# A change to a kernel

A Trainium2 kernel in Tile for eight cores. Each change is traced through the code before it is run; then its result is given, and at the end why.

## The inputs

From the reference program:

~~~python
D_MODEL = 1024
BATCH = 1
SEQ = 512
DEPTH = 1
SSM_HEADS = 16
SSM_HEAD_DIM = 64
SSM_D_INNER = SSM_HEADS * SSM_HEAD_DIM
SSM_GROUPS = 2
SSM_STATE = 128
SSM_CONV_DIM = SSM_D_INNER + 2 * SSM_GROUPS * SSM_STATE
GDN_HEADS = 8
GDN_HEAD_K = 128
GDN_HEAD_V = 128
GDN_K_DIM = GDN_HEADS * GDN_HEAD_K
GDN_V_DIM = GDN_HEADS * GDN_HEAD_V
GDN_QKV_DIM = 2 * GDN_K_DIM + GDN_V_DIM
CONV_K = 4
CHUNK = 64
FFN_HIDDEN = -(-8 * D_MODEL // (3 * 256)) * 256
EPS = 1e-6
IN_SPLIT_SIZES = (SSM_D_INNER, SSM_CONV_DIM, SSM_HEADS,
                  GDN_QKV_DIM, GDN_V_DIM, GDN_HEADS, GDN_HEADS,
                  D_MODEL, D_MODEL)
IN_DIM = sum(IN_SPLIT_SIZES)
IN_SPLIT_IDX = tuple(int(i) for i in np.cumsum(IN_SPLIT_SIZES)[:-1])
kernel_name = "hybrid_ssd_gdn_gated_merge_block"
_first_inputs = setup_float32
_narrow_inputs = setup_float32
~~~

## The kernel

This version passes the check below. Parts that the changes do not touch are left out, as marked.

~~~python
from concourse import mybir, bass
from concourse.alu_op_type import AluOpType as A
from concourse.replica_groups import PhysicalAddress, get_dma_mask_from_physical, logical_to_physical_core_id
F = mybir.ActivationFunctionType
BF = mybir.dt.bfloat16
F32 = mybir.dt.float32
SYNC = mybir.DependencyInfo(mybir.DependencyClass.Sync, mybir.DependencyReason.DATA)
NOSYNC = mybir.DependencyInfo(mybir.DependencyClass.NoSync, mybir.DependencyReason.SCHED_ONLY)
C_ZS, C_XS, C_B, C_C, C_DT = 0, 1024, 2048, 2304, 2560
C_Q, C_K, C_V = 2576, 3600, 4624
C_ZG, C_A, C_BETA = 5648, 6672, 6680
C_GS, C_GG = 6688, 7712
EPS = 1e-6
def input_shard_spec():
    ax = ("core_a", "core_b", "hbm")
    return {
        "ssm_dt_bias": (None, ax),
        "ssm_a_log": (None, ax),
        "ssm_d": (None, ax),
        "gdn_a_log": (None, ax),
        "gdn_dt_bias": (None, ax),
    }
def kernel(tc, ins, outs):
    nc = tc.nc
    V, S, PE, G = nc.vector, nc.scalar, nc.tensor, nc.gpsimd
    pid = nc.partition_id()
    grp = pid // 4
    out = outs[0]
    def nosync(after, before):
        tc.add_manual_dep(after.ins, before.ins.name, NOSYNC, reason="act table phase")
    with tc.sbuf_pool(name="sb", bufs=1) as sb, tc.psum_pool(name="ps", bufs=1) as ps:
        _n = [0]
        def T(shape, dt=BF, name=None, tag=None, bufs=1):
            _n[0] += 1
            if tag:
                return sb.tile(shape, dt, name=name or f"t{_n[0]}", tag=tag, bufs=bufs)
            return sb.tile(shape, dt, name=name or f"t{_n[0]}")
        def TB(shape, dt=BF, name=None):
            return T(shape, dt, name, tag="two_k", bufs=24)
        def TT(shape=(128, 512), dt=BF):
            return T(list(shape), dt, tag="tmp", bufs=5)
        def P(tag, shape, dt=F32, bufs=2):
            _n[0] += 1
            return ps.tile(shape, dt, name=f"p{_n[0]}", tag=tag, bufs=bufs)
# ... lines 45 to 50 left out
        HS = [128, 128, 96]
        actR = [T([HS[t], 8, 64], name=f"actR{t}") for t in range(3)]
        bcx = nc.dram_tensor("bcx", [8, 64, 512], BF, kind="Internal").ap()
        shared = [bcx] + [t[:] for t in (gsR, ggR, ysR, ygR, x2t, rall, *actR)]
        with tc.collective(replica_groups=[list(range(8))], shared_outs=shared, sems=15) as cc:
            def a2a(dst, src, sem):
                inc = cc.remote_dma_broadcast_einops(dst[:], src[:], remote_sem=cc.sems[sem], rearrange="R p S f -> S p R f")
                cc.wait_inc(cc.sems[sem], inc, acquire=[dst[:]])
            def ag(dst, src, sem, pat):
                inc = cc.remote_dma_broadcast_einops(dst[:], src[:], remote_sem=cc.sems[sem], repeat=pat)
                cc.wait_inc(cc.sems[sem], inc, acquire=[dst[:]])
            ident = T([128, 128], name="ident")
            ones = T([128, 128], name="ones")
            V.memset(ones[:], 1.0)
            G.affine_select(out=ident[:], in_=ones[:], pattern=[[1, 128]], compare_op=A.is_equal, fill=0.0,
                            base=0, channel_multiplier=-1)
            epsc = T([128, 2], F32, name="epsc")
            V.memset(epsc[:, 0:1], EPS)
            V.memset(epsc[:, 1:2], 128.0 * EPS * EPS)
            half = T([128, 4], F32, name="half")
            V.memset(half[:], 0.5)
            xt = [TB([128, 1024], name=f"x{c}") for c in range(4)]
            for c in range(4):
                nc.sync.dma_start(out=xt[c][:], in_=ins["x"][0, 128 * c:128 * (c + 1), :])
            nrow = T([8, 128], name="nrow")
            G.dma_start(out=nrow[:], in_=ins["norm_mix_w"][0].rearrange("(k p) -> k p", p=128))
            grow = T([4, 3, 128], name="grow")
            G.dma_start(out=grow[:], in_=ins["gdn_conv_w"][0].rearrange("t (b c) -> t b c", b=3)[:, :, bass.ds(pid * 128, 128)])
            scw, scb = ins["ssm_conv_w"][0], ins["ssm_conv_b"]
            brow = T([5, 128], name="brow")
            for h in range(2):
                G.dma_start(out=brow[0:4, h * 64:(h + 1) * 64], in_=scw[:, bass.ds(pid * 64 + 1024, 64)])
                G.dma_start(out=brow[4:5, h * 64:(h + 1) * 64], in_=scb[:, bass.ds(pid * 64 + 1024, 64)])
            win = ins["w_in"][0].rearrange("(k p) c -> p k c", p=128)
            w = {}
            def wload(nm, off):
                w[nm] = TB([128, 8, 128], name="w_" + nm)
                nc.sync.dma_start(out=w[nm][:], in_=win[:, :, bass.ds(off, 128)])
            wload("k", pid * 128 + C_K)
            wab = T([128, 8, 4], name="wab")
            nc.sync.dma_start(out=wab[:, :, 0:2], in_=win[:, :, bass.ds(pid * 2 + C_DT, 2)])
            nc.sync.dma_start(out=wab[:, :, 2:3], in_=win[:, :, bass.ds(pid + C_A, 1)])
            nc.sync.dma_start(out=wab[:, :, 3:4], in_=win[:, :, bass.ds(pid + C_BETA, 1)])
            bias4 = T([128, 3], name="bias4")
            alog = T([128, 3], name="alog")
            dcol = T([128, 1], name="dcol")
            nc.sync.dma_start(out=bias4[:, 0:2], in_=ins["ssm_dt_bias"][0:1, :].to_broadcast([128, 2]))
            nc.sync.dma_start(out=bias4[:, 2:3], in_=ins["gdn_dt_bias"][0:1, :].to_broadcast([128, 1]))
            nc.sync.dma_start(out=alog[:, 0:2], in_=ins["ssm_a_log"][0:1, :].to_broadcast([128, 2]))
            nc.sync.dma_start(out=alog[:, 2:3], in_=ins["gdn_a_log"][0:1, :].to_broadcast([128, 1]))
            w["bc"] = TB([128, 8, 64], name="w_bc")
            nc.sync.dma_start(out=w["bc"][:], in_=win[:, :, bass.ds(pid * 64 + C_B, 64)])
            wload("q", pid * 128 + C_Q)
            wload("v", pid * 128 + C_V)
            srow = T([5, 128], name="srow")
            G.dma_start(out=srow[0:4, :], in_=scw[:, bass.ds(pid * 128, 128)])
            G.dma_start(out=srow[4:5, :], in_=scb[:, bass.ds(pid * 128, 128)])
            wload("xs", pid * 128 + C_XS)
            wload("zs", pid * 128 + C_ZS)
            wload("zg", pid * 128 + C_ZG)
            lrow = T([17, 128], name="lrow")
            nc.sync.dma_start(out=lrow[0:8], in_=ins["norm_ffn_w"][0].rearrange("(k p) -> k p", p=128))
            nc.sync.dma_start(out=lrow[8:16], in_=ins["ssm_norm_w"][0].rearrange("(k p) -> k p", p=128))
            nc.sync.dma_start(out=lrow[16:17], in_=ins["gdn_norm_w"][:, :])
            wload("gs", pid * 128 + C_GS)
            nc.sync.dma_start(out=dcol[0:64, :], in_=ins["ssm_d"][:, 0:1].to_broadcast([64, 1]))
            nc.sync.dma_start(out=dcol[64:128, :], in_=ins["ssm_d"][:, 1:2].to_broadcast([64, 1]))
            wload("gg", pid * 128 + C_GG)
            xo = TB([128, 1024], name="xo")
            nc.sync.dma_start(out=xo[0:64], in_=ins["x"][0, bass.ds(pid * 64, 64), :])
            fwb = T([128, 256], name="fwb")
            for c in range(4):
                nc.sync.dma_start(out=fwb[c * 32:(c + 1) * 32, :],
                                  in_=ins["final_norm_w"][c * 256:(c + 1) * 256].unsqueeze(0).to_broadcast([32, 256]))
            bulk = []
            def bload(deep=4, **kw):
                d = nc.sync.dma_start(**kw)
                if len(bulk) >= deep:
                    tc.add_manual_dep(d.ins, bulk[-deep].ins.name, SYNC, reason="bound the queue ahead of the exchanges")
                bulk.append(d)
                return d
            wps, wpg, wo = (T([128, 8, 1024], name=n) for n in ("wps", "wpg", "wo"))
            for t, key in ((wps, "w_proj_ssm"), (wpg, "w_proj_gdn"), (wo, "w_out")):
                src = ins[key][0].rearrange("(k p) c -> p k c", p=128)
                for k in range(8):
                    bload(out=t[:, k], in_=src[:, k])
            wf = T([128, 8, 2, 352], name="wf")
            fsrc = ins["w_ffn_in"][0].rearrange("(k p) c -> p k c", p=128)
            for k in range(0, 8, 4):
                wfl2 = bload(out=wf[:, k:k + 4, 0, :], in_=fsrc[:, k:k + 4, bass.ds(pid * 352, 352)])
                wfl = bload(out=wf[:, k:k + 4, 1, :], in_=fsrc[:, k:k + 4, bass.ds(pid * 352 + 2816, 352)])
            tri = T([128, 128], name="tri")
            G.affine_select(out=tri[:], in_=ones[:], pattern=[[1, 128]], compare_op=A.is_ge, fill=0.0,
                            base=0, channel_multiplier=-1)
            neg = T([128, 128], name="neg")
            V.memset(neg[:], 0.0)
            G.affine_select(out=neg[:], in_=neg[:], pattern=[[1, 128]], compare_op=A.is_ge, fill=-1e30,
                            base=0, channel_multiplier=-1)
            lmask = []
            for l in range(7):
                b = 1 << l
                m = T([128, 128], name=f"lm{l}")
                mv = m[:].rearrange("p (n h r) -> p n h r", h=2, r=b)
                V.memset(m[:], 0.0)
                V.memset(mv[:, :, 1, :], -1.0)
                nb = 128 // (2 * b)
                G.affine_select(out=m[:], in_=m[:], pattern=[[-2 * b, nb], [0, 2 * b]], compare_op=A.is_ge, fill=0.0,
                                base=0, channel_multiplier=1)
                G.affine_select(out=m[:], in_=m[:], pattern=[[2 * b, nb], [0, 2 * b]], compare_op=A.is_ge, fill=0.0,
                                base=b - 1, channel_multiplier=-1)
                lmask.append(m)
            Pb, M = [None], [None]
            for l in range(1, 7):
                MP = TB([128, 2, 4, 128], name=f"MP{l}")
                G.memset(MP[:, 1], 0.0)
                Pb.append(MP[:, 1])
                M.append(MP[:, 0])
            ub = [T([128, 515], name=f"u{i}") for i in range(2)]
            ubc = T([128, 259], name="ubc")
            V.memset(ubc[0:64, 0:3], 0.0)
            for t in ub:
                V.memset(t[:, 0:3], 0.0)
            S.preload_act_table_set("natural_log_exp_and_others")
            def nv(i):
                return i.rearrange("p a b -> p (a b)")
            ss = T([128, 5], F32, name="ss")
            lnr, rst = T([128, 4], F32), T([128, 4], F32)
            junkA, junkV = TB([128, 1024]), TB([128, 1024])
            cols = T([128, 64], F32, name="cols")
            hT = T([128, 8, 512], name="hT")
            CW = {"q": 8, "k": 12, "v": 16, "bc": 20, "xs": 26}
            diag, hlast = {}, []
            def mkdiag(nm, eng):
                diag[nm] = T([128, 4, 128], name="dg_" + nm)
                for j in range(4):
                    cw = cols[:, CW[nm] + j:CW[nm] + j + 1]
                    if eng is V:
                        di = V.tensor_scalar(diag[nm][:, j, :], in0=ident[:], scalar1=cw, scalar2=None, op0=A.mult)
                        if hlast:
                            nosync(di, hlast[0])
                    else:
                        G.tensor_scalar(diag[nm][:, j, :], in0=ident[:], scalar1=cw, scalar2=1.0, op0=A.mult, op1=A.mult)
            def sqA(src, o):
                S.activation(junkA[:, 0:src.shape[1]], src, F.Square, accum_out=o)
            def sqV(src, o):
                V.scalar_tensor_tensor(junkV[:, 0:src.shape[1]], in0=src, scalar=1.0, in1=src, op0=A.mult, op1=A.mult, accum_out=o)
            def proj1(pm, nm, k):
                PE.matmul(pm[:], lhsT=w[nm][:, k, :], rhs=hT[:, k, :], start=(k == 0), stop=(k == 7))
            ENG = mybir.EngineType
            with tc.manual_schedule(engines={ENG.PE, ENG.DVE, ENG.Activation}):
                pwm = P("mm", [128, 512])
                def warm(n):
                    for _ in range(n):
                        PE.matmul(pwm[:], lhsT=xt[0][:, 0:128], rhs=xt[0][:, 0:512], start=True, stop=True)
                pts_ = [P("cA" if i < 2 else "cB", [128, 2, 4, 128], BF) for i in range(4)]
                pc = P("ms", [128, 64], BF)
                for c in range(4):
                    warm((2, 2, 1, 0)[c])
                    for k in range(8):
                        PE.transpose(pts_[k // 2][:, k % 2, c, :], xt[c][:, k * 128:(k + 1) * 128], ident[:])
                    if c == 2:
                        PE.transpose(pc[:, 0:8], nrow[:], ident[0:8, 0:8])
                warm(1)
                for b in range(3):
                    PE.transpose(pc[:, 8 + 4 * b:12 + 4 * b], grow[:, b, :], ident[0:4, 0:4])
                sqA(xt[0][:], ss[:, 0:1])
                sqA(xt[1][:], ss[:, 1:2])
                sqA(xt[3][:, 0:512], ss[:, 3:4])
                sqV(xt[2][:], ss[:, 2:3])
                V.tensor_copy(cols[:, 0:8], pc[:, 0:8])
                sqV(xt[3][:, 512:1024], ss[:, 4:5])
                V.tensor_tensor(ss[:, 3:4], ss[:, 3:4], ss[:, 4:5], op=A.add)
                pab = P("ms", [128, 4, 4])
                pmk = P("mm", [128, 512])
                def abproj(k):
                    for c in range(4):
                        PE.matmul(pab[:, c, :], lhsT=hT[:, k, c * 128:(c + 1) * 128], rhs=wab[:, k, :],
                                  start=(k == 0 and c == 0), stop=(k == 7), skip_group_check=True)
                rbf = T([128, 4], name="rbf")
                Rr = T([128, 512], name="Rr")
                for k in range(8):
                    src = nv(pts_[k // 2][:, k % 2])
                    if k % 2:
                        S.activation(hT[:, k, :], src, F.Copy, scale=cols[:, k:k + 1])
                    else:
                        hv = V.tensor_scalar(hT[:, k, :], in0=src, scalar1=cols[:, k:k + 1], scalar2=None, op0=A.mult)
                    if k == 1:
                        S.activation(lnr[:], ss[:, 0:4], F.Ln, scale=1.0 / 1024, bias=epsc[:, 0:1])
                        S.activation(rst[:], lnr[:], F.Exp, scale=-0.5)
                        V.tensor_copy(rbf[:], rst[:])
                    proj1(pmk, "k", k)
                    if k == 3:
                        pR = P("cA", [128, 4, 128])
                        for c in range(4):
                            PE.matmul(pR[:, c, :], lhsT=rbf[:, c:c + 1].to_broadcast([128, 128]), rhs=ident[:], start=True, stop=True)
                    if k >= 4:
                        abproj(k - 4)
                S.copy(Rr[:], nv(pR[:]))
                for k in range(4, 8):
                    abproj(k)
                PE.transpose(pc[:, 20:25], brow[:], ident[0:5, 0:5])
                V.tensor_copy(cols[:, 8:25], pc[:, 8:25])
                mkdiag("k", V)
                hlast.append(hv)
                ea = T([128, 3], F32)
                S.activation(ea[:], alog[:], F.Exp)
            man = tc.manual_schedule(engines={ENG.PE})
            man.__enter__()
            fillq = []
            def fill(n=1):
                for _ in range(n):
                    if fillq:
                        fillq.pop(0)()
            st = {}
            def f_proj(nm, post):
                def f(k):
                    if k == 0:
                        st[nm] = P("mm", [128, 512])
                    proj1(st[nm], nm, k)
                    if k == 7 and post is not None:
                        post(st[nm])
                return [lambda k=k: f(k) for k in range(8)]
            def f_conv(i, nm, post):
                def f(j):
                    if j == 0:
                        st["c" + nm] = P("ms" if nm == "k" else "mm", [128, 512])
                    PE.matmul(st["c" + nm][:], lhsT=diag[nm][:, j, :], rhs=ub[i][:, j:j + 512], start=(j == 0), stop=(j == 3))
                    if j == 3:
                        post(st["c" + nm])
                return [lambda j=j: f(j) for j in range(4)]
            def ucopy(i, pm, eng):
                return V.tensor_tensor(ub[i][:, 3:515], pm[:], Rr[:], op=A.mult)
            u4 = T([128, 4, 4], F32)
            V.tensor_tensor(u4[:], pab[:], rst[:].unsqueeze(2).to_broadcast([128, 4, 4]), op=A.mult)
            V.tensor_tensor(u4[:, :, 0:3], u4[:, :, 0:3], bias4[:].unsqueeze(1).to_broadcast([128, 4, 3]), op=A.add)
            u4i = V.tensor_scalar(u4[:, :, 3], in0=u4[:, :, 3], scalar1=-1.0, scalar2=None, op0=A.mult)
            nosync(ucopy(0, pmk, V), u4i)
            mkdiag("bc", V)
            mkdiag("q", G)
            bch = T([128, 1], F32)
            nosync(V.tensor_scalar(bch[:], in0=cols[:, 24:25], scalar1=0.5, scalar2=None, op0=A.mult), hv)
            pbc = P("mm", [128, 256])
            def bcproj(k):
                for hf in range(2):
                    PE.matmul(pbc[hf * 64:(hf + 1) * 64], lhsT=w["bc"][:, k, :], rhs=hT[:, k, hf * 256:(hf + 1) * 256],
                              start=(k == 0), stop=(k == 7), skip_group_check=True)
            for k in range(6):
                bcproj(k)
            ab3, en3, l3, sp3 = (T([128, 4, 4], F32) for _ in range(4))
            S.activation(ab3[:], u4[:], F.Abs)
            S.activation(en3[:], ab3[:], F.Exp, scale=-1.0)
            last_ln = S.activation(l3[:], en3[:], F.Ln, bias=1.0)
            pxt = S.preload_act_table_set("exp_and_others")
            nosync(pxt, last_ln)
            explist = []
            def xact(*a, **kw):
                i = S.activation(*a, **kw)
                nosync(i, pxt)
                explist.append(i)
                return i
            V.scalar_tensor_tensor(sp3[:], in0=u4[:], scalar=0.0, in1=l3[:], op0=A.max, op1=A.add)
            gv = T([128, 3, 4], F32, name="gv")
            V.scalar_tensor_tensor(gv[:], in0=sp3[:, :, 0:3].rearrange("p c h -> p h c"), scalar=-1.0,
                                   in1=ea[:].unsqueeze(2).to_broadcast([128, 3, 4]), op0=A.mult, op1=A.mult)
            ghi, glo = T([128, 3, 4]), T([128, 3, 4])
            V.tensor_copy(ghi[:], gv[:])
            V.tensor_tensor(glo[:], gv[:], ghi[:], op=A.subtract)
            beta = T([128, 4], F32)
            xact(beta[:], sp3[:, :, 3], F.Exp, scale=-1.0)
            late = []
            qf = f_proj("q", lambda pm: late.append(ucopy(1, pm, V)))
            KQ = T([128, 2, 512], name="KQ")
            def tsilu(dst, pcv):
                th = T([128, 512], F32, tag="f2k", bufs=2)
                xact(th[:], pcv[:], F.Tanh, scale=0.5)
                return V.scalar_tensor_tensor(dst, in0=th[:], scalar=1.0, in1=pcv[:], op0=A.add, op1=A.mult)
            for f in f_conv(0, "k", lambda pcv: tsilu(KQ[:, 0, :], pcv)):
                f()
            for k in (6, 7):
                bcproj(k)
            for hf in range(2):
                V.tensor_tensor(ubc[hf * 64:(hf + 1) * 64, 3:259], pbc[hf * 64:(hf + 1) * 64], Rr[hf * 64:(hf + 1) * 64, hf * 256:(hf + 1) * 256], op=A.mult)
            V.tensor_tensor(ubc[64:128, 0:3], pbc[0:64, 253:256], Rr[0:64, 253:256], op=A.mult)
            pg = P("cB", [128, 2, 12])
            for i, m in enumerate((tri, ones)):
                PE.matmul(pg[:, i, :], lhsT=m[:], rhs=nv(ghi[:]), start=True, stop=False)
                PE.matmul(pg[:, i, :], lhsT=m[:], rhs=nv(glo[:]), start=False, stop=True)
            EG, E = [None] * 2, [None] * 3
            def rows(h, tag):
                pr = P(tag, [128, 4, 128])
                for c in range(4):
                    PE.matmul(pr[:, c, :], lhsT=ghi[:, h, c:c + 1].to_broadcast([128, 128]), rhs=tri[:], start=(c == 0), stop=False,
                              skip_group_check=True)
                    PE.matmul(pr[:, c, :], lhsT=glo[:, h, c:c + 1].to_broadcast([128, 128]), rhs=tri[:], start=False, stop=True,
                              skip_group_check=True)
                return pr
            def decay(h, pr):
                PE.matmul(pr[:], lhsT=ident[:], rhs=neg[:].unsqueeze(1).to_broadcast([128, 4, 128]), start=False, stop=True,
                          skip_group_check=True)
                E[h] = T([128, 4, 128], name=f"E{h}")
                for c in range(4):
                    xact(E[h][:, c, :], pr[:, c, :], F.Exp, bias=ngc[:, h * 4 + c:h * 4 + c + 1])
            cc3 = T([128, 3, 12], F32, name="cc3")
            ngc = T([128, 12], F32)
# ... lines 355 to 357 left out
            V.tensor_tensor(cc3[:, 1, :], cc3[:, 2, :], cc3[:, 0, :], op=A.subtract)
            pr2 = rows(2, "cA")
            decay(2, pr2)
            silus = []
            pls = [None]
            mp1 = []
            def silu(o, i, **kw):
                if pls[0] is None:
                    pls[0] = S.preload_act_table_set("silu_and_others")
                    for a in explist + mp1:
                        nosync(pls[0], a)
                a = S.activation(o, i, F.Silu, **kw)
                nosync(a, pls[0])
                silus.append(a)
                return a
            vT, BT, CT, xsT = (T([128, 512], name=n) for n in ("vT", "BT", "CT", "xsT"))
            zg, zs = T([128, 512], name="zg"), T([128, 512], name="zs")
            pcb = P("ms", [128, 256])
            for j in range(4):
                PE.matmul(pcb[:], lhsT=diag["bc"][:, j, :], rhs=ubc[:, j:j + 256], start=(j == 0), stop=(j == 3))
            xth = T([128, 512], F32, tag="f2k", bufs=2)
            xh, th_ = xth[:, 0:256], xth[:, 256:512]
            xact(xh[:], pcb[:], F.Identity, scale=0.5, bias=bch[:, 0:1])
            xact(th_[:], xh[:], F.Tanh)
            bcs = T([64, 512], name="bcs")
# ... lines 383 to 388 left out
            for c in range(4):
                PE.matmul(pss[:, c:c + 1], lhsT=sqk[:, c * 128:(c + 1) * 128], rhs=ones[:, 0:1], start=True, stop=True)
            pk = P("cB", [128, 4, 128])
            for c in range(4):
# ... lines 393 to 396 left out
            ex3 = T([128, 3, 12], F32, name="ex3")
            xact(ex3[:], cc3[:], F.Exp)
            sse, rec, Dc, sqs = (T([128, 4], F32) for _ in range(4))
            V.tensor_scalar(sse[:], in0=pss[:], scalar1=4.0 * EPS, scalar2=None, op0=A.add)
            V.reciprocal(rec[:], sse[:])
            V.tensor_tensor(Dc[:], rec[:], beta[:], op=A.mult)
# ... lines 403 to 405 left out
            def b4(t):
                return t[:].unsqueeze(1).to_broadcast([128, 4, 128])
            M[0] = TT((128, 4, 128))
            V.tensor_tensor(M[0][:], AKk[:], b4(lmask[0]), op=A.mult)
            UT = TB([128, 2, 4, 128], name="UT")
            Ut, Tt = UT[:, 0], UT[:, 1]
            uti = V.tensor_tensor(Ut, M[0][:], b4(ident), op=A.add)
            defer = list(late)
            m1i = V.tensor_tensor(M[1], AKk[:], b4(lmask[1]), op=A.mult)
            nosync(m1i, uti)
            for hf in range(2):
                defer.append(V.scalar_tensor_tensor(bcs[:, hf * 256:(hf + 1) * 256], in0=th_[hf * 64:(hf + 1) * 64], scalar=1.0,
                                                    in1=xh[hf * 64:(hf + 1) * 64], op0=A.add, op1=A.mult))
            ag(bcx, bcs, 14, "R p f -> S R p f")
            bt_ = G.dma_start(out=BT[:], in_=bcx[bass.ds(grp * 2, 2)].rearrange("r p f -> (r p) f"))
            ct_ = G.dma_start(out=CT[:], in_=bcx[bass.ds(grp * 2 + 4, 2)].rearrange("r p f -> (r p) f"))
            for l in range(2, 7):
                mi = G.tensor_tensor(M[l], AKk[:], b4(lmask[l]), op=A.mult)
            p2 = P("cB", [128, 64], BF)
            PE.transpose(p2[:, 0:5], srow[:], ident[0:5, 0:5])
            PE.transpose(p2[:, 18:35], lrow[:], ident[0:17, 0:17])
            colc = [V.tensor_copy(cols[:, 26:31], p2[:, 0:5]), V.tensor_copy(cols[:, 38:55], p2[:, 18:35])]
            def egs(h, tag):
                pr = rows(h, tag)
                EG[h] = T([128, 512], name=f"EG{h}")
                xact(EG[h][:], nv(pr[:]), F.Exp)
                return pr
            pr0 = egs(0, "ms")
            TAG = ("cA", "cB")
            for hf in range(2):
                pt = P(TAG[hf], [128, 2, 128])
                for c in range(2):
                    PE.matmul(pt[:, c], lhsT=Ut[:, hf * 2 + c], rhs=ident[:], start=True, stop=True)
                tti = V.tensor_copy(Tt[:, hf * 2:hf * 2 + 2], pt[:])
            for i_ in defer:
                nosync(i_, tti)
            pr1 = egs(1, "ms")
            for nm in ("v", "xs"):
                mkdiag(nm, G)
            VK = T([128, 4, 2, 128], name="VK")
            kd, qn = T([128, 4, 128], name="kd"), T([128, 4, 128], name="qn")
# ... lines 447 to 450 left out
            for c in (1, 2, 3):
                G.tensor_scalar(dgq[:, c], in0=ident[:], scalar1=ex3[:, 0, 8 + c:9 + c], scalar2=1.0, op0=A.mult, op1=A.mult)
            vf = f_proj("v", lambda pm: ucopy(0, pm, S))
            fillq += vf[0:2]
            fillq += f_conv(1, "q", lambda pcv: tsilu(KQ[:, 1, :], pcv))
            fillq += vf[2:8]
            xf = f_proj("xs", lambda pm: ucopy(1, pm, S))
            fillq += xf[0:4]
            fillq += f_conv(0, "v", lambda pcv: silu(vT[:], pcv[:]))
            fillq += xf[4:8]
            def scaled(pm):
                t = T([128, 512], F32, tag="f2k", bufs=2)
                V.tensor_tensor(t[:], pm[:], Rr[:], op=A.mult)
                return t
            zf = f_proj("zs", lambda pm: silu(zs[:], scaled(pm)[:]))
            fillq += zf[0:2]
            fillq += f_conv(1, "xs", lambda pcv: silu(xsT[:], pcv[:], bias=cols[:, 30:31]))
            fillq += zf[2:8]
            zgi = []
            def zgpost(pm):
                silu(zg[:], scaled(pm)[:])
                zgi.append(G.tensor_scalar(zg[:], in0=zg[:], scalar1=cols[:, 54:55], scalar2=1.0, op0=A.mult, op1=A.mult))
            fillq += f_proj("zg", zgpost)
            fillq += f_proj("gs", None)
            fillq += f_proj("gg", None)
            def ev(ap3, b, odd):
                return ap3.rearrange("p c (n h r) -> p c n h r", h=2, r=b)[:, :, :, odd, :]
            for l in range(1, 7):
                b = 1 << l
                for hf in range(2):
                    hs = slice(hf * 2, hf * 2 + 2)
                    pp = P(TAG[hf], [128, 2, 64])
                    for c in range(2):
                        rhs = Tt[:, hf * 2 + c].rearrange("p (n h r) -> p n h r", h=2, r=b)[:, :, 0, :]
                        PE.matmul(pp[:, c], lhsT=M[l][:, hf * 2 + c], rhs=rhs, start=True, stop=True)
                    cp = S.copy(ev(Pb[l][:, hs], b, 0), pp[:].rearrange("p c (n r) -> p c n r", r=b))
                    if l == 1:
                        mp1.append(cp)
                if l == 1:
                    decay(0, pr0)
                    decay(1, pr1)
                fill(3)
                ptus = []
                for hf in range(2):
                    hs = slice(hf * 2, hf * 2 + 2)
                    ptu = P(TAG[hf], [128, 2, 2, 64])
                    for c in range(2):
                        cg = hf * 2 + c
                        if l < 6:
                            rhs = Pb[l][:, cg].rearrange("p (n h r) -> p n h r", h=2, r=b)[:, :, 0, :]
                            PE.matmul(ptu[:, 0, c], lhsT=Ut[:, cg], rhs=rhs, start=True, stop=True)
                    for c in range(2):
                        cg = hf * 2 + c
                        rhs = Ut[:, cg].rearrange("p (n h r) -> p n h r", h=2, r=b)[:, :, 1, :]
                        PE.matmul(ptu[:, 1, c], lhsT=Pb[l][:, cg], rhs=rhs, start=True, stop=True)
                    if l < 6:
                        tv = ev(Tt[:, hs], b, 0)
                        V.tensor_tensor(tv, ptu[:, 0].rearrange("p c (n r) -> p c n r", r=b), tv, op=A.add)
                    ptus.append(ptu)
                for hf in range(2):
                    hs = slice(hf * 2, hf * 2 + 2)
                    uv = ev(Ut[:, hs], b, 1)
                    uvi = V.tensor_tensor(uv, ptus[hf][:, 1].rearrange("p c (n r) -> p c n r", r=b), uv, op=A.add)
                if l == 1:
                    for i_ in colc:
                        nosync(i_, uvi)
                if l == 2:
                    pkn = P("ms", [128, 4, 128], BF)
                    for c in range(4):
                        PE.transpose(pkn[:, c, :], KQ[:, 0, c * 128:(c + 1) * 128], ident[:])
                    for c in range(4):
                        V.tensor_scalar(VK[:, c, 1, :], in0=pkn[:, c, :], scalar1=nege[:, c:c + 1], scalar2=None, op0=A.mult)
                        S.activation(kd[:, c, :], pkn[:, c, :], F.Copy, scale=kds[:, c:c + 1])
                if l == 3:
                    qsq = T([128, 512], name="qsq")
# ... lines 526 to 532 left out
                if l == 4:
                    pqn = P("ms", [128, 4, 128], BF)
                    for c in (1, 2, 3):
                        PE.transpose(pqn[:, c, :], KQ[:, 1, c * 128:(c + 1) * 128], ident[:])
                    S.copy(qn[:, 1:4], pqn[:, 1:4])
                    pbn = P("ms", [128, 4, 128], BF)
                    for c in range(4):
                        PE.transpose(pbn[:, c, :], BT[:, c * 128:(c + 1) * 128], ident[:])
                    Bn = T([128, 4, 128], name="Bn")
                    S.copy(Bn[:], pbn[:])
                if l == 5:
                    pvn = P("ms", [128, 4, 128], BF)
                    for c in range(4):
                        PE.transpose(pvn[:, c, :], vT[:, c * 128:(c + 1) * 128], ident[:])
# ... lines 547 to 571 left out
            XW = T([128, 4, 2, 128], name="XW")
# ... lines 573 to 605 left out
            Z = T([128, 3, 128], name="Z")
# ... lines 607 to 628 left out
            for d in (wfl2, wfl):
                tc.add_manual_dep(d.ins, ysi.ins.name, SYNC, reason="bulk load after the exchange")
# ... lines 631 to 648 left out
            def lact(*a, **kw):
                i = S.activation(*a, **kw)
                nosync(i, pl)
                return i
            e1s, sgt, sgl = {}, {}, []
            def gate_clamp(nm):
                e1s[nm] = T([128, 512], F32, tag="f2k", bufs=2)
                i = V.tensor_tensor(e1s[nm][:], st[nm][:], Rr[:], op=A.mult)
                V.tensor_scalar(e1s[nm][:], in0=e1s[nm][:], scalar1=-80.0, scalar2=None, op0=A.max)
                return i
            def gate_act(nm, dst, sem):
                e1 = e1s[nm]
                lact(e1[:], e1[:], F.Exp, scale=-1.0)
                lact(e1[:], e1[:], F.Ln, bias=1.0)
                sg = T([128, 8, 64], name="sg_" + nm)
                lact(nv(sg[:]), e1[:], F.Exp, scale=-1.0)
                a2a(dst, sg, sem)
            def gate_act1(nm):
                lact(e1s[nm][:], e1s[nm][:], F.Exp, scale=-1.0)
            def gate_ln(nm):
                lact(e1s[nm][:], e1s[nm][:], F.Ln, bias=1.0)
            def gate_sig(nm):
                sg = T([128, 8, 64], name="sg_" + nm)
                sgt[nm] = sg
                sgl.append(lact(nv(sg[:]), e1s[nm][:], F.Exp, scale=-1.0))
# ... lines 674 to 721 left out
            def tproj(wt, rhs, hf, tag):
                pm = P(tag, [128, 4, 64])
                for m in range(4):
                    for k in range(8):
                        mm = hf * 4 + m
                        first.append(PE.matmul(pm[:, m, :], lhsT=wt[:, k, mm * 128:(mm + 1) * 128], rhs=rhs(k), start=(k == 0), stop=(k == 7)))
                return pm
            wd = [[None] * 8 for _ in range(3)]
            dsrc = ins["w_ffn_down"][0].rearrange("(r h) c -> h r c", h=352)
            def wdload(i, gate=None, deep=4):
                t, r = (0, 2, 1)[i // 8], i % 8
                wd[t][r] = TB([128, 1024], name=f"wd{t}_{r}")
                d = bload(deep, out=wd[t][r][0:HS[t]], in_=dsrc[t * 128:t * 128 + HS[t], r])
                if gate is not None:
                    tc.add_manual_dep(d.ins, gate.ins.name, SYNC, reason="bulk load after the exchange")
# ... lines 737 to 763 left out
            def x2res(q):
                hf, m0 = q // 2, q % 2 * 2
                V.tensor_tensor(x2b[q][:], pms[q][:], xoT[:, q * 2:q * 2 + 2, :], op=A.add)
                V.tensor_tensor(sq2[:, q * 2:q * 2 + 2, :], x2b[q][:], x2b[q][:], op=A.mult)
            pms = [P("cA" if i < 2 else "cB", [128, 2, 64]) for i in range(4)]
            def wout(hf, m, ks):
                mm = hf * 4 + m
                for k in ks:
                    PE.matmul(pms[mm // 2][:, mm % 2, :], lhsT=wo[:, k, mm * 128:(mm + 1) * 128], rhs=mg[:, k, :],
                              start=(k == 0 and mm % 2 == 0), stop=(k == 7), skip_group_check=True)
# ... lines 774 to 791 left out
            def xk(k):
                return x2q[k // 2][:, k % 2].rearrange("p r f -> p (r f)")
            fl = []
            rf2 = T([128, 256], name="rf2")
            acts = [TT((128, 8, 64))[0:HS[t]] for t in range(3)]
            def silu(dst, src):
                i_ = S.activation(dst, src, F.Silu)
                nosync(i_, pl2)
                fl.append(i_)
# ... lines 801 to 866 left out
            def down(t, r, h):
                for c in range(4):
                    PE.matmul(pd[h][c * 32:(c + 1) * 32], lhsT=actR[t][:, r, h * 32:(h + 1) * 32],
                              rhs=wd[t][r][0:HS[t], c * 256:(c + 1) * 256], start=False, stop=(t == 1 and r == 7), skip_group_check=True)
# ... lines 871 to 874 left out
            def fsq(h):
                jk = TT((128, 256))
                sf = T([128, 1], F32)
                nosync(S.activation(jk[:], pd[h][:], F.Square, accum_out=sf[:]), pl3)
                sfs.append(sf)
            of = [T([128, 256], name=f"of{i}") for i in range(2)]
            def fnorm(h):
                pf = P("ms", [128, 1])
                PE.matmul(pf[:], lhsT=quad[:], rhs=sfs[h][:], start=True, stop=True)
                lf, rfin = T([128, 1], F32), T([128, 1], F32)
                S.activation(lf[:], pf[:], F.Ln, scale=1.0 / 1024, bias=epsc[:, 0:1])
                S.activation(rfin[:], lf[:], F.Exp, scale=-0.5)
                V.scalar_tensor_tensor(of[h][:], in0=pd[h][:], scalar=rfin[:], in1=fwb[:], op0=A.mult, op1=A.mult)
# ... lines 888 to 918 left out
~~~

## The check

Each version is built for the chip and then run in the instruction-level simulator with its race detector on. The run must end, and the outputs must be finite and agree with the reference within bounds. A version can fail by a data race, a semaphore race, a deadlock, NaN or inf, wrong values, a read of memory that it has not written, or a refusal by the build. The simulator fills memory that was never written with NaN and refuses most reads of bytes that still belong to an earlier tile. Tile gives a tile its slot at its first write; tiles of one tag take their slots in the order in which the code first writes them, while other ready work may be reordered; a deadlock over slots is found when the kernel is built. The race detector takes semaphore waits and drains, with what follows from them, as order. Queue order serves between TensorE's matmuls and transposes, except in the row-tile case below; on another engine it does not order a compute instruction's write after an earlier compute instruction's read, whatever the distance. It also counts as data races, when nothing orders them, two engines on one PSUM bank and 32-partition quadrant, reads included; two matmuls from different row tiles of one tiling mode into one bank and quadrant; and two Pool instructions in which different Q7 cores both read or both write the same 16 partitions, the cores being counted from each operand's start partition. A wait on an engine's compute instruction covers its earlier compute instructions. Most reads of SBUF or PSUM bytes last written under another tensor's name are refused, padding included.

## Change 1, to the kernel above

~~~diff
--- before.py
+++ after.py
@@ -73,14 +73,9 @@
             for c in range(4):
                 nc.sync.dma_start(out=xt[c][:], in_=ins["x"][0, 128 * c:128 * (c + 1), :])
             nrow = T([8, 128], name="nrow")
-            G.dma_start(out=nrow[:], in_=ins["norm_mix_w"][0].rearrange("(k p) -> k p", p=128))
+            nc.sync.dma_start(out=nrow[:], in_=ins["norm_mix_w"][0].rearrange("(k p) -> k p", p=128))
             grow = T([4, 3, 128], name="grow")
-            G.dma_start(out=grow[:], in_=ins["gdn_conv_w"][0].rearrange("t (b c) -> t b c", b=3)[:, :, bass.ds(pid * 128, 128)])
-            scw, scb = ins["ssm_conv_w"][0], ins["ssm_conv_b"]
-            brow = T([5, 128], name="brow")
-            for h in range(2):
-                G.dma_start(out=brow[0:4, h * 64:(h + 1) * 64], in_=scw[:, bass.ds(pid * 64 + 1024, 64)])
-                G.dma_start(out=brow[4:5, h * 64:(h + 1) * 64], in_=scb[:, bass.ds(pid * 64 + 1024, 64)])
+            nc.sync.dma_start(out=grow[:], in_=ins["gdn_conv_w"][0].rearrange("t (b c) -> t b c", b=3)[:, :, bass.ds(pid * 128, 128)])
             win = ins["w_in"][0].rearrange("(k p) c -> p k c", p=128)
             w = {}
             def wload(nm, off):
@@ -91,6 +86,11 @@
             nc.sync.dma_start(out=wab[:, :, 0:2], in_=win[:, :, bass.ds(pid * 2 + C_DT, 2)])
             nc.sync.dma_start(out=wab[:, :, 2:3], in_=win[:, :, bass.ds(pid + C_A, 1)])
             nc.sync.dma_start(out=wab[:, :, 3:4], in_=win[:, :, bass.ds(pid + C_BETA, 1)])
+            scw, scb = ins["ssm_conv_w"][0], ins["ssm_conv_b"]
+            brow = T([5, 128], name="brow")
+            for h in range(2):
+                nc.sync.dma_start(out=brow[0:4, h * 64:(h + 1) * 64], in_=scw[:, bass.ds(pid * 64 + 1024, 64)])
+                nc.sync.dma_start(out=brow[4:5, h * 64:(h + 1) * 64], in_=scb[:, bass.ds(pid * 64 + 1024, 64)])
             bias4 = T([128, 3], name="bias4")
             alog = T([128, 3], name="alog")
             dcol = T([128, 1], name="dcol")
@@ -103,8 +103,8 @@
             wload("q", pid * 128 + C_Q)
             wload("v", pid * 128 + C_V)
             srow = T([5, 128], name="srow")
-            G.dma_start(out=srow[0:4, :], in_=scw[:, bass.ds(pid * 128, 128)])
-            G.dma_start(out=srow[4:5, :], in_=scb[:, bass.ds(pid * 128, 128)])
+            nc.sync.dma_start(out=srow[0:4, :], in_=scw[:, bass.ds(pid * 128, 128)])
+            nc.sync.dma_start(out=srow[4:5, :], in_=scb[:, bass.ds(pid * 128, 128)])
             wload("xs", pid * 128 + C_XS)
             wload("zs", pid * 128 + C_ZS)
             wload("zg", pid * 128 + C_ZG)
@@ -147,6 +147,7 @@
             G.affine_select(out=neg[:], in_=neg[:], pattern=[[1, 128]], compare_op=A.is_ge, fill=-1e30,
                             base=0, channel_multiplier=-1)
             lmask = []
+            sel = []
             for l in range(7):
                 b = 1 << l
                 m = T([128, 128], name=f"lm{l}")
@@ -154,17 +155,12 @@
                 V.memset(m[:], 0.0)
                 V.memset(mv[:, :, 1, :], -1.0)
                 nb = 128 // (2 * b)
-                G.affine_select(out=m[:], in_=m[:], pattern=[[-2 * b, nb], [0, 2 * b]], compare_op=A.is_ge, fill=0.0,
+                si = G.affine_select(out=m[:], in_=m[:], pattern=[[-2 * b, nb], [0, 2 * b]], compare_op=A.is_ge, fill=0.0,
                                 base=0, channel_multiplier=1)
                 G.affine_select(out=m[:], in_=m[:], pattern=[[2 * b, nb], [0, 2 * b]], compare_op=A.is_ge, fill=0.0,
                                 base=b - 1, channel_multiplier=-1)
+                sel.append(si)
                 lmask.append(m)
-            Pb, M = [None], [None]
-            for l in range(1, 7):
-                MP = TB([128, 2, 4, 128], name=f"MP{l}")
-                G.memset(MP[:, 1], 0.0)
-                Pb.append(MP[:, 1])
-                M.append(MP[:, 0])
             ub = [T([128, 515], name=f"u{i}") for i in range(2)]
             ubc = T([128, 259], name="ubc")
             V.memset(ubc[0:64, 0:3], 0.0)
@@ -189,37 +185,42 @@
                         if hlast:
                             nosync(di, hlast[0])
                     else:
-                        G.tensor_scalar(diag[nm][:, j, :], in0=ident[:], scalar1=cw, scalar2=1.0, op0=A.mult, op1=A.mult)
+                        di = G.tensor_scalar(diag[nm][:, j, :], in0=ident[:], scalar1=cw, scalar2=1.0, op0=A.mult, op1=A.mult)
+                return di
             def sqA(src, o):
                 S.activation(junkA[:, 0:src.shape[1]], src, F.Square, accum_out=o)
             def sqV(src, o):
                 V.scalar_tensor_tensor(junkV[:, 0:src.shape[1]], in0=src, scalar=1.0, in1=src, op0=A.mult, op1=A.mult, accum_out=o)
             def proj1(pm, nm, k):
                 PE.matmul(pm[:], lhsT=w[nm][:, k, :], rhs=hT[:, k, :], start=(k == 0), stop=(k == 7))
+            def ucopy(i, pm, eng):
+                return V.tensor_tensor(ub[i][:, 3:515], pm[:], Rr[:], op=A.mult)
             ENG = mybir.EngineType
             with tc.manual_schedule(engines={ENG.PE, ENG.DVE, ENG.Activation}):
-                pwm = P("mm", [128, 512])
+                pwm = P("mm", [128, 4, 128])
                 def warm(n):
                     for _ in range(n):
-                        PE.matmul(pwm[:], lhsT=xt[0][:, 0:128], rhs=xt[0][:, 0:512], start=True, stop=True)
+                        PE.matmul(pwm[:], lhsT=ones[:], rhs=ones[:].unsqueeze(1).to_broadcast([128, 4, 128]), start=True, stop=True)
                 pts_ = [P("cA" if i < 2 else "cB", [128, 2, 4, 128], BF) for i in range(4)]
                 pc = P("ms", [128, 64], BF)
+                warm(6)
                 for c in range(4):
-                    warm((2, 2, 1, 0)[c])
                     for k in range(8):
                         PE.transpose(pts_[k // 2][:, k % 2, c, :], xt[c][:, k * 128:(k + 1) * 128], ident[:])
-                    if c == 2:
-                        PE.transpose(pc[:, 0:8], nrow[:], ident[0:8, 0:8])
-                warm(1)
+                    if c in (1, 2):
+                        warm(1)
+                PE.transpose(pc[:, 0:8], nrow[:], ident[0:8, 0:8])
                 for b in range(3):
                     PE.transpose(pc[:, 8 + 4 * b:12 + 4 * b], grow[:, b, :], ident[0:4, 0:4])
+                warm(3)
                 sqA(xt[0][:], ss[:, 0:1])
                 sqA(xt[1][:], ss[:, 1:2])
-                sqA(xt[3][:, 0:512], ss[:, 3:4])
+                sqA(xt[3][:], ss[:, 3:4])
                 sqV(xt[2][:], ss[:, 2:3])
-                V.tensor_copy(cols[:, 0:8], pc[:, 0:8])
-                sqV(xt[3][:, 512:1024], ss[:, 4:5])
-                V.tensor_tensor(ss[:, 3:4], ss[:, 3:4], ss[:, 4:5], op=A.add)
+                V.tensor_copy(cols[:, 0:20], pc[:, 0:20])
+                mkk = mkdiag("k", G)
+                mkq = mkdiag("q", G)
+                nosync(sel[3], mkk)
                 pab = P("ms", [128, 4, 4])
                 pmk = P("mm", [128, 512])
                 def abproj(k):
@@ -228,32 +229,39 @@
                                   start=(k == 0 and c == 0), stop=(k == 7), skip_group_check=True)
                 rbf = T([128, 4], name="rbf")
                 Rr = T([128, 512], name="Rr")
+                def evV(k):
+                    return V.tensor_scalar(hT[:, k, :], in0=nv(pts_[k // 2][:, k % 2]), scalar1=cols[:, k:k + 1], scalar2=None, op0=A.mult)
+                def evS(k):
+                    S.activation(hT[:, k, :], nv(pts_[k // 2][:, k % 2]), F.Copy, scale=cols[:, k:k + 1])
+                for k in (0, 1, 2):
+                    evV(k)
+                S.activation(lnr[:], ss[:, 0:4], F.Ln, scale=1.0 / 1024, bias=epsc[:, 0:1])
+                S.activation(rst[:], lnr[:], F.Exp, scale=-0.5)
+                V.tensor_copy(rbf[:], rst[:])
+                for k in (3, 5):
+                    evS(k)
+                for k in (4, 6, 7):
+                    hv = evV(k)
                 for k in range(8):
-                    src = nv(pts_[k // 2][:, k % 2])
-                    if k % 2:
-                        S.activation(hT[:, k, :], src, F.Copy, scale=cols[:, k:k + 1])
-                    else:
-                        hv = V.tensor_scalar(hT[:, k, :], in0=src, scalar1=cols[:, k:k + 1], scalar2=None, op0=A.mult)
-                    if k == 1:
-                        S.activation(lnr[:], ss[:, 0:4], F.Ln, scale=1.0 / 1024, bias=epsc[:, 0:1])
-                        S.activation(rst[:], lnr[:], F.Exp, scale=-0.5)
-                        V.tensor_copy(rbf[:], rst[:])
                     proj1(pmk, "k", k)
                     if k == 3:
                         pR = P("cA", [128, 4, 128])
                         for c in range(4):
                             PE.matmul(pR[:, c, :], lhsT=rbf[:, c:c + 1].to_broadcast([128, 128]), rhs=ident[:], start=True, stop=True)
-                    if k >= 4:
-                        abproj(k - 4)
                 S.copy(Rr[:], nv(pR[:]))
-                for k in range(4, 8):
+                k0 = ucopy(0, pmk, V)
+                for k in range(8):
                     abproj(k)
-                PE.transpose(pc[:, 20:25], brow[:], ident[0:5, 0:5])
-                V.tensor_copy(cols[:, 8:25], pc[:, 8:25])
-                mkdiag("k", V)
+                warm(1)
                 hlast.append(hv)
                 ea = T([128, 3], F32)
                 S.activation(ea[:], alog[:], F.Exp)
+            Pb, M, mpi = [None], [None], []
+            for l in range(1, 7):
+                MP = TB([128, 2, 4, 128], name=f"MP{l}")
+                mpi.append(G.memset(MP[:, 1], 0.0))
+                Pb.append(MP[:, 1])
+                M.append(MP[:, 0])
             man = tc.manual_schedule(engines={ENG.PE})
             man.__enter__()
             fillq = []
@@ -278,24 +286,16 @@
                     if j == 3:
                         post(st["c" + nm])
                 return [lambda j=j: f(j) for j in range(4)]
-            def ucopy(i, pm, eng):
-                return V.tensor_tensor(ub[i][:, 3:515], pm[:], Rr[:], op=A.mult)
             u4 = T([128, 4, 4], F32)
             V.tensor_tensor(u4[:], pab[:], rst[:].unsqueeze(2).to_broadcast([128, 4, 4]), op=A.mult)
             V.tensor_tensor(u4[:, :, 0:3], u4[:, :, 0:3], bias4[:].unsqueeze(1).to_broadcast([128, 4, 3]), op=A.add)
             u4i = V.tensor_scalar(u4[:, :, 3], in0=u4[:, :, 3], scalar1=-1.0, scalar2=None, op0=A.mult)
-            nosync(ucopy(0, pmk, V), u4i)
-            mkdiag("bc", V)
-            mkdiag("q", G)
             bch = T([128, 1], F32)
-            nosync(V.tensor_scalar(bch[:], in0=cols[:, 24:25], scalar1=0.5, scalar2=None, op0=A.mult), hv)
             pbc = P("mm", [128, 256])
             def bcproj(k):
                 for hf in range(2):
                     PE.matmul(pbc[hf * 64:(hf + 1) * 64], lhsT=w["bc"][:, k, :], rhs=hT[:, k, hf * 256:(hf + 1) * 256],
                               start=(k == 0), stop=(k == 7), skip_group_check=True)
-            for k in range(6):
-                bcproj(k)
             ab3, en3, l3, sp3 = (T([128, 4, 4], F32) for _ in range(4))
             S.activation(ab3[:], u4[:], F.Abs)
             S.activation(en3[:], ab3[:], F.Exp, scale=-1.0)
@@ -326,7 +326,12 @@
                 return V.scalar_tensor_tensor(dst, in0=th[:], scalar=1.0, in1=pcv[:], op0=A.add, op1=A.mult)
             for f in f_conv(0, "k", lambda pcv: tsilu(KQ[:, 0, :], pcv)):
                 f()
-            for k in (6, 7):
+            pcb5 = P("cA", [128, 8], BF)
+            PE.transpose(pcb5[:, 0:5], brow[:], ident[0:5, 0:5])
+            nosync(V.tensor_copy(cols[:, 20:25], pcb5[:, 0:5]), u4i)
+            V.tensor_scalar(bch[:], in0=cols[:, 24:25], scalar1=0.5, scalar2=None, op0=A.mult)
+            mkdiag("bc", V)
+            for k in range(8):
                 bcproj(k)
             for hf in range(2):
                 V.tensor_tensor(ubc[hf * 64:(hf + 1) * 64, 3:259], pbc[hf * 64:(hf + 1) * 64], Rr[hf * 64:(hf + 1) * 64, hf * 256:(hf + 1) * 256], op=A.mult)
~~~

### Trace

1. Hunks in order.
 - Hunks 1 to 3: the loads of `nrow`, `grow`, `brow` and `srow` move from `G` to `nc.sync`; `brow`, `scw` and `scb` move below `wab`.
 - Hunk 4: `sel` collects the first select of each mask; the `MP` tiles (tag `two_k`) leave this place.
 - Hunk 5 (long): `mkdiag` returns `di`; `ucopy` moves up; `pwm` becomes `[128, 4, 128]` and multiplies `ones`; one `pc` copy now covers columns 0:20; `sqA` takes the whole of `xt[3]`; diagonals k and q are built on `G`; `nosync(sel[3], mkk)` is new; evacuations go through `evV`/`evS`; `ucopy(0, pmk, V)` enters the manual block; a last `warm(1)` is added; the `MP` memsets come after the block.
 - Hunks 6 and 7: the old `ucopy`, diagonals, `bch` and early `bcproj` are removed.
 - Hunk 8: new `pcb5` on tag `cA`, the copy to `cols[:, 20:25]`, `bch`, diagonal bc, and eight `bcproj` calls.

2. Loads on the sync queue. `scw` is now defined before `brow` and before `srow`, so no name is used early. The Trainium skill's DMA page says that a cast needs SWDGE, so a dtype change on these loads would be refused. Destinations are bf16. `norm_ffn_w`, `ssm_norm_w`, the biases and `w_in` already go to bf16 tiles through `nc.sync`. No printed line gives the dtype of the conv weights by itself, but the inputs appear uniform. A small doubt stays open. Completion is still tracked per tile, so the transposes wait for their own loads.

3. PSUM shapes. `pwm` is 4*128*4 = 2048 bytes, one bank. The moving operand is `ones` broadcast to 512 columns, and `decay` feeds `neg` in the same form. `V.memset(ones[:], 1.0)` writes all of `ones` before any use, and nothing rewrites it. Legal and initialised.

4. `pc` contents. `nrow` gives columns 0:8. `grow` gives 8:12, 12:16 and 16:20 for b = 0, 1, 2. The copy reads 0:20, all written. Diagonal q reads `cols` 8..11 and k reads 12..15, both inside that copy. v reads 16..19 later. The bc diagonal reads 20..23 and `bch` reads 24; both follow the new copy from `pcb5`, which is traced first. Every column has a writer before its reader.

5. `pcb5`. The transpose yields five bf16 columns, an odd count, so by the PSUM page the half-word after the last element is zeroed: column 5 of an 8-column tile. The copy reads 0:5 only. Nothing else lives in that bank.

6. Slots of `cA` (two). First writes run pts0, pts1, `pR`, `pcb5`, `pr2`. `pR` needs pts0 released, that is evacuations 0 and 1, both on DVE ahead of the `rbf` copy. `pcb5` needs pts1 released, evacuations 2 and 3. `pr2` then takes the slot of `pR` after `S.copy(Rr[:], nv(pR[:]))`. `pcb5` is freed by a DVE copy ordered behind `u4i`; `u4i` needs `pab`, whose matmuls stand earlier on PE. No ring here.

7. Can the manual orders lock? DVE: `sqV(xt[2])`, `cols` copy, evV 0, 1, 2, `rbf`, evV 4, 6, 7, `ucopy`. ACT: three squares, Ln, Exp, evS 3, evS 5, `Rr`, `ea`. PE: warm, transposes, proj 0..3, `pR`, proj 4..7, `abproj`, warm.
 - Ln waits for the DVE square, which comes first there.
 - `rbf` waits for Exp, and ACT has nothing from the manual DVE order in front of Exp except that square.
 - Proj 3 waits for evS 3; proj 7 waits for evV 7.
 - `ucopy` waits for `pmk` complete and for `Rr`; `Rr` waits for `pR`, issued after proj 3.

 All edges run forward.

8. Do DVE and ACT read one bank at once? pts1 holds k = 2 (DVE) and k = 3 (ACT); pts2 holds k = 4 (DVE) and k = 5 (ACT). Reads against reads count as a collision. These pairs are accesses to one tile by two engines, and the framework serialises a same-bank pair within a tensor. In traced order evS 3 waits for evV 2, and evV 4 waits for evS 5, because `for k in (3, 5)` is traced before `for k in (4, 6, 7)`. Does evS 5 wait for a DVE instruction behind evV 4? No: ACT before it needs nothing from DVE behind evV 2. Ordered, without a cycle. pts3 (6, 7) is DVE alone.

9. Tag `mm`: `pwm`, `pmk`, `pbc`, then q and others. The last `warm(1)` rewrites `pwm`, extending its life to the end of the block; PE comes to it without waiting on `pbc`. `pbc` is first written in the eight-call loop, after the k convolution, before the `qf` uses can begin. It takes a slot freed by `pwm` or by `ucopy`. Tag `ms`: `pc`, `pab`, then conv k; `pc` is now released sooner, at the 0:20 copy.

10. Tag `two_k`, 24 slots. Tiles: four x, nine weights besides `w_bc` excluded, counted as k, q, v, xs, zs, zg, gs, gg (8), `w_bc` (1), `xo` (1), giving 14; two junk tiles give 16; six `MP` give 22; `UT` gives 23. The phrase "nine weights" above is corrected by this list: nine include `w_bc`. No tile before `UT` needs a release, so moving `MP` behind junk blocks nothing. `G.memset(MP[:, 1], 0.0)` still precedes the `Pb` copies, and `M[l]` is written whole before its matmul.

11. `nosync(sel[3], mkk)` holds an earlier-traced select behind a later diagonal. Does `mkk` depend on `sel[3]`? `mkk` needs `ident` and `cols`; `cols` needs `pc`, PE transposes and loads. The DVE memsets of the masks precede the selects and need none of them. lm3 is read first by the `M[3]` product. No cycle. The code already uses such backward edges with `colc` and `defer`. Both ends are Pool instructions, so an unsynchronised edge is an issue order and carries no data.

12. Conv k: reads `diag["k"]` from Pool and `ub[0]`, whose columns 0:3 are memset and 3:515 come from `ucopy`. The data edges cross engines and get semaphores. `Rr` is bound before the call. Pool touches no PSUM: it reads `ident` and `cols`, both starting at partition 0, so each core meets only its own partitions.

13. Norm: `ss` 0, 1 and 3 come from ACT and 2 from DVE, and the full square of `xt[3]` replaces the two halves and their add. Column 4 is unused, and Ln reads 0:4. The values stay the same up to rounding. The norm's Square, Ln and Exp all run before `pxt`, as `nosync(pxt, last_ln)` and the data that `last_ln` needs through `rst` and `u4` place them.

14. Weighing. Nothing found breaks order, initialisation or legality. The riskiest new access is the crossed ACT/DVE reading of pts2, closed by `for k in (3, 5)` standing before `for k in (4, 6, 7)` in one tile that the framework serialises. Remaining doubts are the dtypes of the moved loads and the left-out lines 355 to 405. The forecast is a pass.

Verdict before the run: it passes the check (chance of passing: 86 in 100).

### Result

The version passed the check.

## Why change 1 passed

A near version deadlocked:

~~~text
concourse.bass_interp.DeadlockException: Deadlock detected!
Core 0, ins I-220, InstDMACopy from kernel.py::127 deadlocked waiting for instruction I-984, InstTensorTensor from kernel.py::633 to complete in instruction I-220
Core 0, ins I-221, InstDMACopy from kernel.py::127 deadlocked waiting for instruction I-984, InstTensorTensor from kernel.py::633 to complete in instruction I-221
Core 0, ins I-221, InstDMACopy from kernel.py::127 deadlocked waiting for instruction I-220, InstDMACopy from kernel.py::127 to start in instruction I-221
[cut]
~~~

From that version to this one:

~~~diff
--- before.py
+++ after.py
@@ -162,10 +162,4 @@
                 sel.append(si)
                 lmask.append(m)
-            Pb, M, mpi = [None], [None], []
-            for l in range(1, 7):
-                MP = TB([128, 2, 4, 128], name=f"MP{l}")
-                mpi.append(G.memset(MP[:, 1], 0.0))
-                Pb.append(MP[:, 1])
-                M.append(MP[:, 0])
             ub = [T([128, 515], name=f"u{i}") for i in range(2)]
             ubc = T([128, 259], name="ubc")
@@ -228,5 +222,4 @@
                 mkq = mkdiag("q", G)
                 nosync(sel[3], mkk)
-                nosync(mpi[0], mkq)
                 pab = P("ms", [128, 4, 4])
                 pmk = P("mm", [128, 512])
@@ -264,4 +257,10 @@
                 ea = T([128, 3], F32)
                 S.activation(ea[:], alog[:], F.Exp)
+            Pb, M, mpi = [None], [None], []
+            for l in range(1, 7):
+                MP = TB([128, 2, 4, 128], name=f"MP{l}")
+                mpi.append(G.memset(MP[:, 1], 0.0))
+                Pb.append(MP[:, 1])
+                M.append(MP[:, 0])
             man = tc.manual_schedule(engines={ENG.PE})
             man.__enter__()
~~~

The place that could most easily have broken is the Pool clearing of the `MP` tiles. They share tag `two_k` with `junkA` and `junkV`, and Tile first writes tiles of one tag in code order.

The near version memset `MP1` before the junk tiles' first use and added `nosync(mpi[0], mkq)`. `mkq` reads `cols`. On DVE the manual order puts `sqV(xt[2][:], ss[:, 2:3])`, the first write of `junkV`, before `V.tensor_copy(cols[:, 0:20], pc[:, 0:20])`. So `MP1` waited for `mkq`, `mkq` for the copy, the copy for `sqV`, and `sqV` for `MP1`'s first write. Free slots do not help, because the order itself closes the ring.

The message likely shows only the aftermath: I-220 and I-221, DMA copies, wait for I-984, a TensorTensor. That fits `wfl2` and `wfl` held on `ysi`; it does not name the ring's pair.

Here the `MP` loop follows `S.activation(ea[:], alog[:], F.Exp)`, after the junk writes, and the edge is gone. `nosync(sel[3], mkk)` remains, but the masks are not `two_k` tiles and nothing that `mkk` waits for reads them. The rule on first writes is the checker's stated one.

On a chip. No chip run of this version is shown, and a pass in the simulator leaves that open.

The trace in hindsight. Step 10 looked at the right move, and its counts recompute: 14, 16, 22 and 23 of 24 slots. It closed the risk by free slots alone, without the first-write order through `junkV`, so the decisive reason is half present. Step 7 left that edge out too.

Step 1 is false in its numbering: "Hunk 8: new `pcb5` on tag `cA`". The diff has nine hunks; `pcb5` is in the ninth, the `MP` removal in the fifth. Step 11's "lm3 is read first by the `M[3]` product" is false too: the second select of that mask reads `m` in place before that, but `mkk` does not wait for it, so the step's conclusion stands.

The pass settles step 2's dtype doubt for the build. Step 9's `mm` order after `pbc` and step 14's doubt rested partly on left-out lines. Step 8 relied on Tile serialising one tensor's bank, as its page states.

To carry over. When a first write of a shared-tag tile is delayed by a scheduling edge, follow which later first writes of that tag stand behind it, and whether a manual engine order puts one of them ahead of what the edge waits for, even if slots are free.
